# A change to a kernel

A Trainium2 kernel in Tile. Each change is traced through the code before it is run; then its result is given, and at the end why.

## The inputs

From the reference program:

~~~python
D_MODEL = 1024
BATCH = 1
SEQ = 1024
DEPTH = 1
HG_EXPAND = 128
HG_HEADS = D_MODEL // HG_EXPAND
HG_DK = HG_EXPAND
HG_DV = D_MODEL // HG_HEADS
HG_QK = HG_HEADS * HG_DK
HG_WIDTH = HG_HEADS * HG_DV
HG_CHUNK = 64
RET_HEADS = D_MODEL // 256
RET_DK = D_MODEL // RET_HEADS
RET_DV = 2 * RET_DK
RET_QK = RET_HEADS * RET_DK
RET_WIDTH = RET_HEADS * RET_DV
RET_CHUNK = 128
ROPE_BASE = 10000.0
D_FF = 4 * D_MODEL
DEEPNORM_ALPHA = (2 * DEPTH) ** 0.25
DEEPNORM_BETA = (8 * DEPTH) ** -0.25
LN_EPS = 1e-5
HEAD_NORM_EPS = 1e-6
ADA_SCALE = 0.1
IN_SIZES = (HG_QK, HG_QK, HG_WIDTH, HG_WIDTH,
            RET_QK, RET_QK, RET_WIDTH, RET_WIDTH,
            D_MODEL, D_MODEL)
IN_WIDTH = sum(IN_SIZES)
kernel_name = "hgrn2_retention_gated_hybrid_deepnorm_adaln"
_drawn_inputs = setup_inputs
def setup_inputs(seed: int = 0) -> dict:
    key = jax.random.key(seed)
    ks = jax.random.split(key, 20)
    f32 = jnp.float32
    def nrm(k, shape, scale):
        return jax.random.normal(k, shape, f32) * scale
    x = nrm(ks[0], (BATCH, SEQ, D_MODEL), 1.0)
    c = nrm(ks[1], (BATCH, D_MODEL), 1.0)
    positions = jnp.broadcast_to(jnp.arange(SEQ, dtype=jnp.int32), (BATCH, SEQ))
    lb_logits = nrm(ks[2], (DEPTH, HG_QK), 0.5)
    w_ada = nrm(ks[3], (DEPTH, D_MODEL, 6 * D_MODEL), ADA_SCALE * D_MODEL ** -0.5)
    b_ada = nrm(ks[4], (DEPTH, 6 * D_MODEL), 0.01)
    w_in = nrm(ks[5], (DEPTH, D_MODEL, IN_WIDTH), D_MODEL ** -0.5)
    w_pa = nrm(ks[6], (DEPTH, HG_WIDTH, D_MODEL), HG_WIDTH ** -0.5)
    w_pb = nrm(ks[7], (DEPTH, RET_WIDTH, D_MODEL), RET_WIDTH ** -0.5)
    w_o = nrm(ks[8], (DEPTH, D_MODEL, D_MODEL), DEEPNORM_BETA * D_MODEL ** -0.5)
    ln1_g = 1.0 + nrm(ks[9], (DEPTH, D_MODEL), 0.02)
    ln1_b = nrm(ks[10], (DEPTH, D_MODEL), 0.02)
    w_up = nrm(ks[11], (DEPTH, D_MODEL, D_FF), D_MODEL ** -0.5)
    b_up = nrm(ks[12], (DEPTH, D_FF), 0.02)
    w_down = nrm(ks[13], (DEPTH, D_FF, D_MODEL), DEEPNORM_BETA * D_FF ** -0.5)
    b_down = nrm(ks[14], (DEPTH, D_MODEL), 0.02)
    ln2_g = 1.0 + nrm(ks[15], (DEPTH, D_MODEL), 0.02)
    ln2_b = nrm(ks[16], (DEPTH, D_MODEL), 0.02)
    return {"x": x, "c": c, "positions": positions, "lb_logits": lb_logits,
            "w_ada": w_ada, "b_ada": b_ada, "w_in": w_in, "w_pa": w_pa, "w_pb": w_pb,
            "w_o": w_o, "ln1_g": ln1_g, "ln1_b": ln1_b, "w_up": w_up, "b_up": b_up,
            "w_down": w_down, "b_down": b_down, "ln2_g": ln2_g, "ln2_b": ln2_b}
def setup_inputs(seed=0):
    import zlib
    import numpy as np
    out = dict(_drawn_inputs(seed))
    spreads = {}
    factors = {'b_ada': 4.632,
     'ln1_g': 2.721,
     'ln1_b': 2.771,
     'b_up': 4.681,
     'b_down': 18.06,
     'ln2_g': 8.215,
     'ln2_b': 8.181}
    for name, (base, spread) in spreads.items():
        noise = np.random.default_rng([zlib.crc32(name.encode()), seed]).standard_normal(out[name].shape)
        drawn = base * np.exp(spread * noise) if base else spread * noise
        out[name] = __import__('jax').numpy.asarray(drawn.astype(out[name].dtype))
    for name, factor in factors.items():
        out[name] = (out[name] * factor).astype(out[name].dtype)
    return out
~~~

## The kernel

This version passes the check below. Parts that the changes do not touch are left out, as marked.

~~~python
import math
from contextlib import ExitStack
import numpy as np
import concourse.bass as bass
import concourse.tile as tile
from concourse import mybir
F32 = mybir.dt.float32
F32R = mybir.dt.float32r
I32 = mybir.dt.int32
U8 = mybir.dt.uint8
AF = mybir.ActivationFunctionType
ALU = mybir.AluOpType
PSUM = bass.MemoryType.PSUM
DRAM = bass.MemoryType.DRAM
P = 128
T = 1024
D = 1024
KT = D // P
HH = 8
RH = 4
DFF = 4 * D
FT = DFF // P
# ... lines 23 to 25 left out
C_HQ, C_HF, C_HI, C_HG = 0, 1024, 2048, 3072
C_RQ, C_RK, C_RV, C_RG = 4096, 5120, 6144, 8192
C_GA, C_GB = 10240, 11264
B_ADA, B_C, B_G1, B_B1, B_UP, B_LB = 0, 48, 56, 64, 72, 104
N_ROWS = 112
# ... lines 31 to 37 stand in the diff
N_MASK8 = P + 64 + 3 * 384
ADA_ORDER = [(s, g) for s in (S_GATE2, S_GATE1, S_SCALE2, S_SHIFT2) for g in range(4)]
H_DEFER = (3, 8)
H_ORDER = ((("hq", 0), ("hq", 1), ("hf", 0), ("hf", 1), ("hi", 0)), (("hi", 0), ("hq", 0), ("hf", 0), ("hq", 1), ("hf", 1)))
def constants():
# ... lines 43 to 50 left out
    lg = np.log1p(-np.exp2(np.float32(-5.0) - np.arange(RH, dtype=np.float32))).astype(np.float32)
# ... lines 52 to 60 left out
    for n, s in enumerate(H_SIZES):
        o = P + 64 + 192 * n
        half, quad = j // s % 4, j // (4 * s) == r // (2 * s)
        m[:, o:o + 64] = (half == r // s % 2 * 2) & quad
        m[:, o + 64:o + 128] = (half == 1) & quad
        m[:, o + 128:o + 192] = (half == 0) & quad
    return c, m
def weave(a, b, na, nb):
    da = db = False
    ia = ib = 0
    while not (da and db):
        if not da and (db or ia * nb <= ib * na):
            ia += 1
            da = next(a, a) is a
        elif not db:
            ib += 1
            db = next(b, b) is b
# ... lines 78 to 84 stand in the diff
    def tile(self, shape, dtype=F32, **kw):
        n, size = math.prod(shape[1:]), 1 if dtype == U8 else 4
        full = -(-n * size // LINE) * LINE // size
        if full == n:
            return self.pool.tile(list(shape), dtype, **kw)
        t = self.pool.tile([shape[0], full], dtype, **kw)[:, :n]
        return t if len(shape) == 2 else t.rearrange("p (a b) -> p a b", a=shape[1])
class Trunk:
    def __init__(self, ctx, tc, ins, out):
        self.ctx, self.tc, self.nc, self.i, self.out = ctx, tc, tc.nc, ins, out
# ... lines 95 to 97 left out
    def later(self, steps, fn):
        self.pend.append([steps, fn])
    def tick(self, flush=False):
        for p in self.pend:
            p[0] -= 1
        while self.pend and (flush or self.pend[0][0] <= 0):
            self.pend.pop(0)[1]()
    def uid(self, s):
        self.n += 1
        return f"{s}_{self.n}"
# ... lines 108 to 110 left out
    def ps(self, tag, shape=(P, 512)):
        bufs = {"d": 3, "a": 2, "b": 1, "c": 2}[tag]
        t = self.psum.tile([P, 512], F32, tag="ps_" + tag, bufs=bufs, name=self.uid("ps" + tag))
        return t[:shape[0], :shape[1]]
    def ut(self, dt=F32R, k=4):
        t = self.up.tile([P, 2048], dt, tag="U", bufs=N_LARGE, name=self.uid("U"))
        return t.rearrange("p (k t) -> p k t", k=k)
    def ublk(self, k, half):
        hi, lo = self.cb[("B11", "B12", "B21", "B22")[2 * (k // 4) + half]]
        return hi[:, k % 4], lo[:, k % 4]
    def split(self, hi, lo, src):
        self.nc.scalar.activation(hi, src, AF.Copy)
        self.nc.vector.tensor_tensor(lo, src, hi.bitcast(F32), op=ALU.subtract)
    def mm3(self, out, wh, wl, uh, ul, start, stop, more=False):
        mm = self.nc.tensor.matmul
        r = mm(out, wh, uh, start=start, stop=False, skip_group_check=more)
        mm(out, wh, ul, start=False, stop=False, skip_group_check=more)
        return r, mm(out, wl, uh, start=False, stop=stop, skip_group_check=more)
    def pieces(self, w, r0, c0):
        return [w[r0 + 512 * i:r0 + 512 * i + 512, c0:c0 + 256].rearrange("(k p) c -> p k c", p=P) for i in (0, 1)]
    def spec_T(self, w, r0, c0, key, place=("w", "w")):
        tiles = []
        for t in (0, 1):
            ops = []
            for i in (0, 1):
                src = (lambda a, t=t: a[:, :, t * P:(t + 1) * P])
# ... lines 137 to 142 left out
    def spec_1(self, ap, key, place="w"):
        return [ap], [(key, place, [((lambda d, a=ap: d if len(a.shape) == 2 else d.rearrange("p (k c) -> p k c", k=a.shape[1])), 0, (lambda a: a))])]
# ... lines 145 to 148 left out
    def specs_S(self, groups):
        V = self.nc.vector
        out, blocks = [], []
        for w, c0, key, inter in groups:
            blk = (lambda a, t, inter=inter: a[:, :, t::2] if inter else a[:, :, t * P:(t + 1) * P])
            st = {}
# ... lines 155 to 178 left out
    def build_stream(self, phases, early):
        self.w_tiles = []
        self.w_pcs = []
        for phase, specs in enumerate(phases):
            base = 0
            for pcs, tiles in specs:
                if pcs in ("next", "here"):
# ... lines 186 to 188 left out
                    continue
                base = len(self.w_pcs)
                self.w_pcs += pcs
                for key, place, ops in tiles:
                    self.w_tiles.append((early.get(key, phase), key, place, ops, list(range(base, base + len(pcs)))))
# ... lines 194 to 196 left out
        self.w_next = self.w_split = self.w_load = 0
    def _load_to(self, n):
        while self.w_load < min(n, len(self.w_pcs)):
            self._load(self.w_load)
            self.w_load += 1
# ... lines 202 to 208 stand in the diff
        while self.w_split < min(n, len(self.w_tiles)):
            phase, key, place, ops, ids = self.w_tiles[self.w_split]
            if phase > self.w_phase:
                return
            self._load_to(max(ids) + 3)
            raws = [self.w_raw[i] for i in ids]
            if place == "raw":
                self.w_done[self.w_split] = raws
                self.w_split += 1
                continue
            if place == "s":
                hi = self.sp.tile([P, 4, P], F32R, tag="bh", bufs=6, name=self.uid("bh"))
                lo = self.sp.tile([P, 4, P], F32R, tag="bl", bufs=6, name=self.uid("bl"))
# ... lines 222 to 225 left out
            if place == "U":
                t = self.ut(k=2)
                hi, lo = t[:, 0], t[:, 1]
            else:
                hi = self.wp.tile([P, 1024], F32R, tag="wh", bufs=3, name=self.uid("wh"))
                lo = self.wp.tile([P, 1024], F32R, tag="wl", bufs=3, name=self.uid("wl"))
# ... lines 232 to 235 left out
    def W(self, key, k=8, ahead=2):
        assert self.w_tiles[self.w_next][1] == key, (self.w_tiles[self.w_next][1], key)
        place = self.w_tiles[self.w_next][2]
        self._split_to(self.w_next + 1 + ahead)
        r = self.w_done.pop(self.w_next)
        self.w_next += 1
        if place in ("raw", "s"):
            return r
        hi, lo = r
        v = (lambda x: x.rearrange("p (k c) -> p k c", k=k))
        return v(hi), v(lo)
    def dense_T(self, wh, wl, half, rhs=None, tag="d"):
        rhs = rhs or self.ublk
        pd = self.ps(tag)
        for k in range(KT):
            uh, ul = rhs(k, half)
            self.mm3(pd, wh[:, k], wl[:, k], uh, ul, k == 0, k == KT - 1)
        return pd
    def combine(self, name, f):
        hi, lo = self.ut(), self.ut()
        self.cb[name] = (hi, lo)
        for j in (0, 2):
            self.split(hi[:, j:j + 2], lo[:, j:j + 2], f[:, j:j + 2])
            yield
    def combos(self, Bf, tp):
        V = self.nc.vector
        def sub(out, a, b):
            for j in (0, 2):
                V.tensor_tensor(out[:, j:j + 2], a[:, j:j + 2], b[:, j:j + 2], op=ALU.subtract)
        t1 = Bf["B11"]
        sub(t1, Bf["B12"], t1)
# ... lines 267 to 280 stand in the diff
        wh, wl = self.W(key + (name,), ahead=4)
        uh, ul = self.cb[cb]
        for k in range(4):
            self.mm3(pd, wh[:, k], wl[:, k], uh[:, k], ul[:, k], first and k == 0, k == 3, more=not first)
    def et(self):
        return self.ev.tile([P, 512], F32, tag="e", bufs=self.e_bufs, name=self.uid("e"))
    def keep(self, src):
        t = self.et()
        self.nc.scalar.activation(t, src, AF.Copy)
        return t
    def seven(self, groups):
        V = self.nc.vector
        Z = self.ps("c")
        self.product(Z, groups[0][0], "A12", "B21", True)
        for g, (key, use) in enumerate(groups):
# ... lines 296 to 299 left out
            X = self.ps("d")
# ... lines 301 to 303 left out
            Y = self.ps("a")
# ... lines 305 to 320 left out
    def consts(self):
# ... lines 322 to 327 left out
        rows = self.st.tile([P, P], F32, name="rows")
# ... lines 329 to 343 left out
        sg = self.small[:, 24:32]
        nc.scalar.activation(sg, c, AF.Sigmoid)
        self.cond = self.small[:, 32:40]
        nc.vector.tensor_tensor(self.cond, c, sg, op=ALU.mult)
        self.mod = cp.tile([P, 48], F32, name="mod")
        self.cols = cp.tile([P, P], F32, name="cols")
        self.rows = rows
# ... lines 351 to 364 left out
        self.lb = self.small[:, 56:64]
        nc.vector.tensor_tensor(self.lb, e, e, op=ALU.subtract)
# ... lines 367 to 381 left out
    def start(self):
        nc, i = self.nc, self.i
        st = self.st
# ... lines 385 to 387 left out
        Bf = {b: self.ut(F32) for b in blocks}
# ... lines 389 to 427 left out
        def turn(k, hf):
# ... lines 429 to 434 left out
            nc.scalar.activation(u, pt, AF.Identity,
                                 scale=self.mod[:, S_SCALE1 * 8 + k:S_SCALE1 * 8 + k + 1],
                                 bias=self.mod[:, S_SHIFT1 * 8 + k:S_SHIFT1 * 8 + k + 1])
# ... lines 438 to 443 left out
        wt = [self.W(("gb", 0, 0), ahead=0), self.W(("gb", 0, 1), ahead=0), self.W(("gb", 1, 0), ahead=0)]
        banks = [[self.ps("d"), self.ps("d")], [self.ps("d"), self.ps("a")], [self.ps("a"), self.ps("b")]]
# ... lines 446 to 462 left out
        for j, ((wh, wl), bk) in enumerate(zip(wt, banks)):
            for hf in (0, 1):
                self.mm3(bk[hf], wh[:, k], wl[:, k], *self.ublk(k, hf), False, True)
# ... lines 466 to 468 left out
        return banks, combos
    def start_end(self, banks, combos):
        nc = self.nc
        for m in range(4):
            if m == 3:
                wh, wl = self.W(("gb", 1, 1))
                banks.append([])
# ... lines 476 to 482 stand in the diff
    def use_gate(self, dst, silu):
        def use(m, half, src, bank):
            nc = self.nc
            t = self.et()
            nc.scalar.activation(t, src, AF.Sigmoid)
            if silu:
                nc.vector.tensor_tensor(t, t, src, op=ALU.mult)
            nc.gpsimd.dma_start(dst(m)[:, half * 512:half * 512 + 512], t)
        return use
    def use_turned(self, dst):
        kept = {}
        def use(m, half, src, bank):
            if m == 0:
                kept[half] = src
                return
            V = self.nc.vector
            sl = slice(half * 512, half * 512 + 512)
            pe, po = kept[half], src
            cos, sin = self.cos[:, sl], self.sin[:, sl]
            t = [self.et() for _ in range(3)]
            V.tensor_tensor(t[0], pe, cos, op=ALU.mult)
            V.tensor_tensor(t[1], pe, sin, op=ALU.mult)
            V.tensor_tensor(t[2], po, sin, op=ALU.mult)
            V.tensor_tensor(t[0], t[0], t[2], op=ALU.subtract)
            V.tensor_tensor(pe, po, cos, op=ALU.mult)
            V.tensor_tensor(t[1], t[1], pe, op=ALU.add)
            for e in (0, 1):
                self.nc.gpsimd.dma_start(dst[e * P:(e + 1) * P, sl], t[e])
# ... lines 511 to 522 left out
    def h_cols(self, p, what, hd):
# ... lines 524 to 526 left out
        wh, wl = self.W((what, p, hd))
# ... lines 528 to 532 left out
        for hf in (0, 1):
            sl = slice(hf * 512, hf * 512 + 512)
            pd = self.dense_T(wh, wl, hf)
# ... lines 536 to 541 left out
            else:
                sg = self.hp.tile([P, 512], F32, tag="sg", bufs=2, name=self.uid("sg"))
# ... lines 544 to 547 left out
    def h_values(self, p):
# ... lines 549 to 552 left out
        for t in range(8):
            pd = self.ps("d", (P, 256))
            for k in range(KT):
                wh, wl = w[k // 4]
# ... lines 557 to 562 left out
    def h_rec(self, p, hd):
# ... lines 564 to 568 left out
        V = nc.vector
# ... lines 570 to 583 left out
        X = self.hX
# ... lines 585 to 596 left out
            D2 = self.hp.tile([P, 2 * B], F32, tag=f"D{2 * ln + 1}", bufs=1, name=self.uid("D"))
            D4 = self.hp.tile([P, B], F32, tag=f"D{2 * ln + 2}", bufs=1, name=self.uid("D"))
# ... lines 599 to 627 left out
        for hf in (0, 1):
# ... lines 629 to 649 left out
                    ns = self.hp.tile([P, P], F32, tag="st", bufs=2, name=self.uid("st"))
# ... lines 651 to 661 left out
            rs = self.hp.tile([P, 4], F32, tag="rs", bufs=2, name=self.uid("rs"))
# ... lines 663 to 688 left out
                sg = self.hp.tile([P, 512], F32, tag="gate", bufs=2, name=self.uid("gate"))
# ... lines 690 to 692 left out
    def h_merge(self):
# ... lines 694 to 696 left out
            t = self.wr.tile([P, 1024], F32, tag="raw", bufs=4, name=self.uid("ohr"))
# ... lines 698 to 702 left out
        for m in range(KT):
            wh, wl = self.W(("pa", m // 2, m % 2))
            for hf in (0, 1):
                sl = slice(hf * 512, hf * 512 + 512)
                sg = self.rt("t", (P, 512), 4)
                nc.sync.dma_start(sg, self.ga_d[m][:, sl])
                pd = self.dense_T(wh, wl, hf, rhs)
# ... lines 710 to 712 left out
    def rotary(self):
        nc = self.nc
        V = nc.vector
        MAG = 12582912.0
        TWO_PI = 2.0 * math.pi
        def parts(v, bits):
# ... lines 719 to 732 left out
        W = 256
# ... lines 734 to 738 left out
        for s in range(T // W):
            cs = slice(s * W, (s + 1) * W)
# ... lines 741 to 761 left out
    def rt(self, tag, shape, bufs, dt=F32):
        return self.rp.tile(list(shape), dt, tag="r_" + tag, bufs=bufs, name=self.uid(tag))
    def r_qk(self, h):
        nc, V = self.nc, self.nc.vector
        st = self.rst[h] = {"q": [], "k": [], "kn": []}
        qh, ql = self.ut(), self.ut()
        nh, nl = self.ut(), self.ut()
        for hf in (0, 1):
            sl = slice(hf * 512, hf * 512 + 512)
            for what in ("rq", "rk"):
                res, t = [], []
                for e in (0, 1):
                    t.append(self.rt("t", (P, 512), 4))
                    nc.sync.dma_start(t[e], (self.rq_d if what == "rq" else self.rk_d)[h][e * P:(e + 1) * P, sl])
                    if what == "rq":
                        hi, lo = qh[:, 2 * hf + e], ql[:, 2 * hf + e]
                    else:
                        hi, lo = (self.rt(c, (P, 512), 2, F32R) for c in ("rkh", "rkl"))
# ... lines 780 to 796 left out
    def r_scores(self, h, hf):
        nc = self.nc
        st = self.rst[h]
# ... lines 800 to 802 left out
        for c in range(4):
            cs = slice(c * P, (c + 1) * P)
            for e in (0, 1):
                f, l = self.mm3(pa[:, cs], k[e][0][:, cs], k[e][1][:, cs], q[e][0][:, cs], q[e][1][:, cs], e == 0, e == 1)
                if e == 0 and prev is not None:
                    self.behind(f, prev)
            prev = l
        sf = self.rt("t", (P, 4, P), 4)
        nc.vector.tensor_tensor(sf, pa.rearrange("p (c i) -> p c i", c=4),
                                self.cst[:, K_CAUSAL:K_CAUSAL + P].unsqueeze(1).to_broadcast([P, 4, P]), op=ALU.mult)
        sh, sl = self.rt("sh", (P, 4, P), 2, F32R), self.rt("sl", (P, 4, P), 2, F32R)
        self.split(sh, sl, sf)
        st.setdefault("s", []).append((sh, sl))
# ... lines 816 to 822 stand in the diff
        for k in range(KT):
# ... lines 824 to 831 stand in the diff
        return hi, lo
# ... lines 833 to 839 stand in the diff
        of = [a[:, n] for a in (self.ut(F32), self.ut(F32)) for n in range(4)]
        for b in (0, 1):
            if b == 1:
                w = [self.W(("rv", h, b, 0), k=4), self.W(("rv", h, b, 1), k=4)]
            bs = slice(b * 256, b * 256 + 256)
            G = [self.ps("c", (P, 256)), self.ps("c", (P, 256))]
            gs = None
            v = early if b == 0 else [self.r_v(h, 0, w)]
            for n in range(8):
                if n < 7:
                    if n + 1 == len(v):
                        v.append(self.r_v(h, n + 1, w))
# ... lines 852 to 854 left out
                vh, vl = v[n]
                hf, c = n // 4, n % 4
                cs = slice(c * P, (c + 1) * P)
# ... lines 858 to 870 left out
                pairs = [(sh[:, c, :], vh), (sl[:, c, :], vh), (sh[:, c, :], vl)]
                if n > 0:
                    for e in (0, 1):
                        qh, ql = st["q"][hf][e]
                        gh, gl = gs[e]
                        pairs += [(qh[:, cs], gh), (ql[:, cs], gh), (qh[:, cs], gl)]
                for i, (l, r) in enumerate(pairs):
                    mm(po, l, r, start=i == 0, stop=i == len(pairs) - 1)
                gs = ns
                nc.scalar.activation(of[n][:, bs], po, AF.Copy, scale=self.cst[:, K_OSC + h * 8 + n:K_OSC + h * 8 + n + 1])
                if b == 1:
                    self.r_norm(h, n, of[n])
                self.tick()
# ... lines 884 to 894 stand in the diff
        self.later(4, lambda: self.r_out(h, n, of))
    def r_out(self, h, n, of):
        nc = self.nc
        pb = self.ps("a")
        for e in range(4):
            nc.tensor.transpose(pb[:, e * P:(e + 1) * P], of[:, e * P:(e + 1) * P], self.ident)
        ot = self.rt("ot", (P, 4, P), 2)
        nc.scalar.activation(ot, pb.rearrange("p (e t) -> p e t", e=4), AF.Copy)
        nc.gpsimd.dma_start(self.or_d[h].rearrange("(e p) t -> p e t", p=P)[:, :, n * P:(n + 1) * P], ot)
    def ada_group(self, sec, g):
        raws = self.W(("ada", sec, g))
        acc = self.rp.tile([P, 256], F32, tag="adacc", bufs=4, name=self.uid("acc"))
        for k in range(KT):
            self.ada_step(acc, raws[k // 4][:, k % 4, :], k, k == 0)
        if sec in (S_SHIFT2, S_SCALE2):
            self.later(3, lambda: self.ada_cols(acc, sec, 2 * g, 2, 1.0 if sec == S_SCALE2 else 0.0, self.ps("a", (P, 2))))
        else:
            self.later(3, lambda: self.ada_row(acc, sec, g))
    def ada_row(self, acc, sec, g):
        nc = self.nc
        pr = self.ps("a", (1, 256))
        nc.tensor.matmul(pr, self.ones, acc, start=True, stop=True)
        br = self.rp.tile([1, 256], F32, tag="brow", bufs=2, name=self.uid("brow"))
        nc.sync.dma_start(br, self.i["b_ada"][0:1, sec * D + 256 * g:sec * D + 256 * g + 256])
        nc.vector.scalar_tensor_tensor(br, pr, 1.0, br, op0=ALU.add, op1=ALU.add)
# ... lines 920 to 926 stand in the diff
        for hf in (0, 1):
            sl = slice(hf * 512, hf * 512 + 512)
            nc.vector.tensor_tensor(on[:, sl], on[:, sl], rg[:, sl], op=ALU.mult)
            self.split(o[:, 0, sl], o[:, 1, sl], on[:, sl])
        return o[:, 0], o[:, 1]
    def r_merge_acc(self, h, mp, os, halves, key, ahead):
        nc, V = self.nc, self.nc.vector
        wh, wl = self.W(key, k=4, ahead=ahead)
        for j in (0, 1):
            m = 2 * mp + j
            ms = slice(j * P, (j + 1) * P)
            for hf in halves:
                sl = slice(hf * 512, hf * 512 + 512)
# ... lines 940 to 944 left out
                pd = self.ps("d")
                for e in range(4):
                    self.mm3(pd, wh[:, e, ms], wl[:, e, ms], os[e][0][:, sl], os[e][1][:, sl], e == 0, e == 3)
                ya = self.y[hf](m // 4)[:, m % 4]
                if h == 0:
                    nc.scalar.activation(ya, pd, AF.Copy)
                else:
                    V.tensor_tensor(ya, ya, pd, op=ALU.add)
                if h == RH - 1:
                    V.tensor_tensor(ya, ya, gb, op=ALU.mult)
                    nc.gpsimd.tensor_tensor(ya, ya, y1, op=ALU.add)
    def row(self, pool, ap, tag):
# ... lines 957 to 967 stand in the diff
    def out_proj(self):
        nc, V, i = self.nc, self.nc.vector, self.i
        op = self.op
        s2, h2 = self.mod[:, S_SCALE2 * 8:S_SCALE2 * 8 + 8], self.mod[:, S_SHIFT2 * 8:S_SHIFT2 * 8 + 8]
        g1 = self.row(op, self.g_d[S_GATE1], "g1")
        xts = []
        def x_rows(t):
            xts.append(op.tile([P, D], F32, tag="xt", bufs=2, name=self.uid("xt")))
            nc.sync.dma_start(xts[t], i["x"][t * P:(t + 1) * P, :])
# ... lines 977 to 984 stand in the diff
            RA = self.row(op, i["ln1_g"], "RA")
            RB = self.row(op, i["ln1_b"], "RB")
            V.tensor_scalar(RA, RA, ALPHA, None, op0=ALU.mult)
            for j in range(2):
                js = slice(j * 512, j * 512 + 512)
                tt = op.tile([P, D], F32, tag="zp", bufs=1, name=self.uid("rb"))
                t0, t1 = tt[:, :512], tt[:, 512:]
                nc.sync.dma_start(t0, self.g_d[S_GATE2][:, js].to_broadcast([P, 512]))
                nc.sync.dma_start(t1, i["b_down"][:, js].to_broadcast([P, 512]))
                V.tensor_tensor(t0, t0, t1, op=ALU.mult)
                V.scalar_tensor_tensor(RB[:, js], RB[:, js], ALPHA, t0, op0=ALU.mult, op1=ALU.add)
            return A, B, RA, RB
        def y_parts(t):
            yh = self.wp.tile([P, 8, P], F32R, tag="wh", bufs=3, name=self.uid("yh"))
            yl = self.wp.tile([P, 8, P], F32R, tag="wl", bufs=3, name=self.uid("yl"))
            for q in (0, 1):
                ks = slice(4 * q, 4 * q + 4)
                self.split(yh[:, ks], yl[:, ks], self.y[t // 4](q)[:, :, t % 4 * P:t % 4 * P + P])
            return yh, yl
        ys = y_parts(0)
        for t in range(8):
            yh, yl = ys
            if t < 7:
# ... lines 1008 to 1014 stand in the diff
                for k in range(KT):
# ... lines 1016 to 1024 stand in the diff
                x_rows(t + 2)
            self.tick()
            if t == 0:
                cf = coefs()
            self.later(1, lambda t=t, z=z: self.out_second(t, z, *cf))
            if t == 6:
                self._split_to(self.w_next + 1)
        self.tick(True)
        drain(self.u2)
    def out_second(self, t, z, A, B, RA, RB):
        nc, V = self.nc, self.nc.vector
        hf, tl = t // 4, t % 4
        ts = slice(tl * P, (tl + 1) * P)
# ... lines 1038 to 1040 left out
        for q in (0, 1):
# ... lines 1042 to 1044 left out
            for k in range(4):
                kk = 4 * q + k
                nc.scalar.activation(self.u2f[f"B{q + 1}{hf + 1}"][:, k, ts], pt[:, k * P:(k + 1) * P], AF.Identity,
                                     scale=A[:, kk:kk + 1], bias=B[:, kk:kk + 1])
        zp = self.op.tile([P, D], F32, tag="zp", bufs=1, name=self.uid("zp"))
        V.tensor_tensor(zp, z, RA, op=ALU.mult)
        V.tensor_tensor(zp, zp, RB, op=ALU.add)
        nc.gpsimd.dma_start(self.z2_d[t], zp)
        if t == 3:
            self.u2 = self.second_parts(0)
        elif t > 3:
            next(self.u2, None)
    def second_parts(self, hf):
# ... lines 1058 to 1150 stand in the diff
    k.up = k.pool("u", "left")
    k.cp = k.pool("const", "left")
    k.wr = k.pool("raw", "left")
    k.psum = k.pool("psum", space=PSUM)
    k.dp = k.pool("dram", space=DRAM)
    dt = lambda name, n, rows=P: [k.dp.tile([rows, T], F32, name=f"{name}{j}") for j in range(n)]
    k.oh_d, k.hg_d = dt("oh_d", HH), dt("hg_d", HH)
# ... lines 1158 to 1164 stand in the diff
    w_in = ins["w_in"]
    kept = []
    for p in range(4):
        kept.append((("hg", p), C_HG + 256 * p, k.use_gate(lambda m, p=p: k.hg_d[2 * p + m], True)))
    light = []
    for h in range(RH):
        for j in (0, 1):
            light.append((("rg", h, j), C_RG + 512 * h + 256 * j,
# ... lines 1173 to 1182 left out
    first = [k.spec_T(w_in, 0, C_GB + 256 * m, ("gb", m)) for m in (0, 1)]
# ... lines 1184 to 1191 left out
    for h in range(RH):
        for b in (0, 1):
            plain.append(k.spec_N(w_in, 0, C_RV + 512 * h + 256 * b, ("rv", h, b)))
            for s, g in ADA_ORDER[4 * h + 2 * b:4 * h + 2 * b + 2]:
                c0 = s * D + 256 * g
                pcs = [ins["w_ada"][512 * i:512 * i + 512, c0:c0 + 256].rearrange("(k p) c -> p k c", p=P) for i in (0, 1)]
                plain.append((pcs, [(("ada", s, g), "raw", None)]))
    for m in range(4):
        plain.append(k.spec_T(ins["w_pa"], 0, 256 * m, ("pa", m)))
    for h in range(RH):
        for hv in (0, 1) if h == RH - 1 else (0,):
            for mp in range(4):
                w = ins["w_pb"][512 * h:512 * h + 512, 256 * mp:256 * mp + 256].rearrange("(k p) c -> p k c", p=P)
                plain.append(k.spec_1(w, ("pb", h, mp, hv)))
                if h == RH - 1:
# ... lines 1207 to 1217 stand in the diff
        with ExitStack() as sx:
            k.wp = k.pool("w0", "left", sx)
            with ExitStack() as s:
                k.st = k.pool("start", "right", s)
                begun = k.start()
            k.sp = k.pool("s", "right", sb)
            k.w_phase = 1
            k.start_end(*begun)
        with ExitStack() as se:
            k.ev = k.pool("ev", "left", se)
            k.rp = k.pool("rot", "left", se)
            k.e_bufs = 12
            k.cos = k.rp.tile([P, T], F32, name="cos")
# ... lines 1231 to 1234 left out
    k.wp = k.pool("w", "left", sw)
    k.w_phase = 2
    with ExitStack() as s:
        k.hp = k.pool("h", "right", s)
        drain(k.reload())
        X = k.ut(F32)
# ... lines 1241 to 1244 left out
        k.hq = [k.up.tile([P, 2048], F32, tag="U", bufs=N_LARGE, name=f"hq{j}")[:, :1536].rearrange("p (w b) -> p w b", w=3)
                for j in (0, 1)]
# ... lines 1247 to 1256 left out
        for _ in k.h_merge():
            k.tick()
    k.wo = []
    with ExitStack() as sy:
# ... lines 1261 to 1275 left out
        with ExitStack() as s:
            k.op = k.pool("op", "right", s)
            k.out_proj()
    with ExitStack() as sh:
        k.w_phase = 3
        k.sp = k.pool("s2", "right", sh)
        with ExitStack() as s:
            k.tp = k.pool("tf", "right", s)
            drain(k.second_parts(1))
            k.up_plain()
            drain(k.combos(k.u2f, k.tp))
        sw.close()
# ... lines 1288 to 1297 stand in the diff
    import concourse.bacc as bacc
    from concourse.bass_utils import run_bass_kernel_spmd
    nc = bacc.Bacc("TRN2", target_bir_lowering=False, num_devices=1)
    arrays, aps = {}, {}
    def put(name, a):
        a = np.ascontiguousarray(a)
        arrays[f"in_{name}"] = a
        aps[name] = nc.dram_tensor(f"in_{name}", a.shape, mybir.dt.from_np(a.dtype), kind="ExternalInput").ap()
    for name in _INS:
        a = np.asarray(inputs[name])
        if name == "x" or name.startswith("w_"):
            a = a.reshape(a.shape[1:])
# ... lines 1310 to 1319 left out
~~~

## The check

Each version is built for the chip and then run in the instruction-level simulator with its race detector on. The run must end, and the outputs must be finite and agree with the reference within bounds. A version can fail by a data race, a semaphore race, a deadlock, NaN or inf, wrong values, a read of memory that it has not written, or a refusal by the build. The simulator fills memory that was never written with NaN and refuses most reads of bytes that still belong to an earlier tile. Tile gives a tile its slot at its first write; tiles of one tag take their slots in the order in which the code first writes them, while other ready work may be reordered; a deadlock over slots is found when the kernel is built.

## Change 1, to the kernel above

~~~diff
--- before.py
+++ after.py
@@ -31,7 +31,7 @@
 S_SHIFT1, S_SCALE1, S_GATE1, S_SHIFT2, S_SCALE2, S_GATE2 = range(6)
 K_ID, K_CAUSAL, K_THETA, K_VSC, K_OSC = 0, 128, 256, 257, 289
 N_CONST = 321
-TAIL = 7
+DOWN_TAIL = 6
 N_LARGE = 14
 H_SIZES = (2, 8, 32)
 N_MASK = P + 64 + 3 * 192
@@ -78,7 +78,7 @@
 def drain(g):
     for _ in g:
         pass
-LINE = 128
+LINE = 256
 class Pool:
     def __init__(self, pool):
         self.pool = pool
@@ -202,7 +202,7 @@
     def _load(self, i):
         ap = self.w_pcs[i]
         t = self.wr.tile([P, 1024], F32, tag="raw", bufs=4, name=self.uid("raw"))
-        v = t if len(ap.shape) == 2 else t.rearrange("p (k c) -> p k c", k=ap.shape[1])
+        v = t[:, :ap.shape[1]] if len(ap.shape) == 2 else t.rearrange("p (k c) -> p k c", k=ap.shape[1])
         self.nc.sync.dma_start(v, ap)
         self.w_raw[i] = v
     def _split_to(self, n):
@@ -267,14 +267,14 @@
         yield
         yield from self.combine("T1", t1)
         yield "T1"
-        t2 = tp.tile([P, 4, 512], F32, tag="tf", bufs=2, name=self.uid("tf"))
-        sub(t2, Bf["B22"], t1)
         t3 = Bf["B12"]
         sub(t3, Bf["B22"], t3)
-        yield from self.combine("T2", t2)
-        t4 = tp.tile([P, 4, 512], F32, tag="tf", bufs=2, name=self.uid("tf"))
+        t2 = Bf["B22"]
+        sub(t2, t2, t1)
+        t4 = tp.tile([P, 4, 512], F32, tag="tf", bufs=1, name=self.uid("tf"))
         sub(t4, Bf["B21"], t2)
         yield
+        yield from self.combine("T2", t2)
         yield from self.combine("T3", t3)
         yield from self.combine("T4", t4)
     def product(self, pd, key, name, cb, first):
@@ -476,7 +476,7 @@
             for hf in (0, 1):
                 if m == 3:
                     banks[3].append(self.dense_T(wh, wl, hf))
-                sg = self.wp.tile([P, 512], F32, tag="gate", bufs=1, name=self.uid("gate"))
+                sg = self.wp.tile([P, 512], F32, tag="gate", bufs=2, name=self.uid("gate"))
                 nc.scalar.activation(sg, banks[m][hf], AF.Sigmoid)
                 nc.gpsimd.dma_start(self.gb_d[m][:, hf * 512:hf * 512 + 512], sg)
         drain(combos)
@@ -816,7 +816,7 @@
     def behind(self, a, b):
         self.tc.add_manual_dep(a.ins, b.ins.name, mybir.DependencyInfo(mybir.DependencyClass.NoSync, mybir.DependencyReason.DATA),
                                reason="accumulation groups of one bank in turn")
-    def r_v(self, h, t, w):
+    def r_v(self, h, t, w, to=None):
         nc = self.nc
         pd = self.ps("d", (P, 256))
         tk = slice(t % 4 * P, (t % 4 + 1) * P)
@@ -824,8 +824,7 @@
             wh, wl = w[k // 4]
             uh, ul = self.ublk(k, t // 4)
             self.mm3(pd, uh[:, tk], ul[:, tk], wh[:, k % 4], wl[:, k % 4], k == 0, k == KT - 1)
-        hi = self.rt("vh", (P, 256), 3, F32R)
-        lo = self.rt("vl", (P, 256), 3, F32R)
+        hi, lo = to or (self.rt("vh", (P, 256), 3, F32R), self.rt("vl", (P, 256), 3, F32R))
         sc = self.cst[:, K_VSC + h * 8 + t:K_VSC + h * 8 + t + 1]
         nc.scalar.activation(hi, pd, AF.Copy, scale=sc)
         nc.vector.scalar_tensor_tensor(lo, pd, sc, hi.bitcast(F32), op0=ALU.mult, op1=ALU.subtract)
@@ -833,7 +832,11 @@
     def r_head(self, h):
         nc, V = self.nc, self.nc.vector
         w = [self.W(("rv", h, 0, 0), k=4), self.W(("rv", h, 0, 1), k=4)]
-        early = [self.r_v(h, 0, w), self.r_v(h, 1, w)]
+        if h == 0:
+            t = self.ut(k=8)
+            early = [self.r_v(h, n, w, (t[:, 2 * n], t[:, 2 * n + 1])) for n in range(4)]
+        else:
+            early = [self.r_v(h, n, w) for n in (0, 1)]
         yield from self.r_qk(h)
         st = self.rst[h]
         mm = nc.tensor.matmul
@@ -884,11 +887,10 @@
                 yield
     def r_norm(self, h, n, of):
         nc, V = self.nc, self.nc.vector
-        b6 = self.rt("b6", (P, 6), 2)
-        mv = self.rt("mv", (P, 2), 2)
+        stat = self.rt("stat", (P, 16), 2)
+        b6, mv, rs = stat[:, 0:6], stat[:, 8:10], stat[:, 12:13]
         V.bn_stats(b6, of)
         V.bn_aggr(mv, b6)
-        rs = self.rt("rs", (P, 1), 2)
         V.tensor_scalar(rs, mv[:, 1:2], HEAD_EPS, None, op0=ALU.add)
         nc.gpsimd.tensor_tensor(rs, rs, self.mhalf[:, :1], op=ALU.pow)
         V.tensor_scalar(of, of, mv[:, 0:1], rs, op0=ALU.subtract, op1=ALU.mult)
@@ -920,7 +922,7 @@
         nc.gpsimd.dma_start(self.g_d[sec][0:1, 256 * g:256 * g + 256], br)
     def r_merge_gate(self, h, e):
         nc = self.nc
-        on, rg = (self.mp.tile([P, T], F32, tag=c, bufs=2, name=self.uid(c)) for c in ("onr", "rgr"))
+        on, rg = (self.wr.tile([P, T], F32, tag="raw", bufs=4, name=self.uid(c)) for c in ("onr", "rgr"))
         nc.sync.dma_start(on, self.or_d[h][e * P:(e + 1) * P, :])
         nc.sync.dma_start(rg, self.rg_d[h][e * P:(e + 1) * P, :])
         o = self.ut(k=2)
@@ -957,11 +959,10 @@
         t = pool.tile([P, D], F32, tag=tag, bufs=1, name=self.uid(tag))
         self.nc.sync.dma_start(t, ap.to_broadcast([P, D]))
         return t
-    def norm_stats(self, pool, b6):
+    def norm_stats(self, stat):
         nc, V = self.nc, self.nc.vector
-        mv = pool.tile([P, 2], F32, tag="mv", bufs=2, name=self.uid("mv"))
-        rs = pool.tile([P, 1], F32, tag="rs", bufs=2, name=self.uid("rs"))
-        V.bn_aggr(mv, b6)
+        mv, rs = stat[:, 16:18], stat[:, 20:21]
+        V.bn_aggr(mv, stat[:, 0:12].rearrange("p (c s) -> p c s", c=2))
         V.tensor_scalar(rs, mv[:, 1:2], LN_EPS, None, op0=ALU.add)
         nc.gpsimd.tensor_tensor(rs, rs, self.mhalf[:, :1], op=ALU.pow)
         return mv, rs
@@ -977,8 +978,8 @@
         x_rows(0)
         x_rows(1)
         def coefs():
-            A = op.tile([P, 8], F32, name="u2A")
-            B = op.tile([P, 8], F32, name="u2B")
+            AB = op.tile([P, 16], F32, name="u2AB")
+            A, B = AB[:, 0:8], AB[:, 8:16]
             V.tensor_tensor(A, self.cols[:, B_G1:B_G1 + 8], s2, op=ALU.mult)
             V.tensor_tensor(B, self.cols[:, B_B1:B_B1 + 8], s2, op=ALU.mult)
             V.tensor_tensor(B, B, h2, op=ALU.add)
@@ -1008,7 +1009,7 @@
                 ys = y_parts(t + 1)
             xt = xts[t]
             z = op.tile([P, D], F32, tag="z", bufs=2, name=self.uid("z"))
-            b6 = op.tile([P, 2, 6], F32, tag="b6", bufs=2, name=self.uid("b6"))
+            stat = op.tile([P, 32], F32, tag="stat", bufs=2, name=self.uid("stat"))
             for ch in (0, 1):
                 cs = slice(ch * 512, ch * 512 + 512)
                 po = self.ps("d")
@@ -1016,9 +1017,9 @@
                     self.mm3(po, yh[:, k], yl[:, k], self.wo[k][0][:, 0, cs], self.wo[k][1][:, 0, cs], k == 0, k == KT - 1)
                 V.tensor_tensor(z[:, cs], po, g1[:, cs], op=ALU.mult)
                 V.scalar_tensor_tensor(z[:, cs], xt[:, cs], ALPHA, z[:, cs], op0=ALU.mult, op1=ALU.add)
-                V.bn_stats(b6[:, ch, :], z[:, cs])
-            mv, rs = self.norm_stats(op, b6)
-            nm = op.tile([P, 1], F32, tag="nm", bufs=2, name=self.uid("nm"))
+                V.bn_stats(stat[:, 6 * ch:6 * ch + 6], z[:, cs])
+            mv, rs = self.norm_stats(stat)
+            nm = stat[:, 24:25]
             V.scalar_tensor_tensor(nm, mv[:, 0:1], -1.0, rs, op0=ALU.mult, op1=ALU.mult)
             nc.scalar.activation(z, z, AF.Identity, scale=rs, bias=nm)
             if t < 6:
@@ -1058,93 +1059,166 @@
         for q in (0, 1):
             b = f"B{q + 1}{hf + 1}"
             yield from self.combine(b, self.u2f[b])
-    def use_square(self, j):
+    def keep_h(self, j, name, t):
+        self.nc.gpsimd.dma_start(self.h_d[j][name], t)
+    def use_square(self, j, tile, last):
+        V = self.nc.vector
+        h = {}
         def use(m, half, src, bank):
             nc = self.nc
             i = 2 * j + m
-            t = self.et()
+            t = tile() if bank else src
             nc.scalar.activation(t, src, AF.Relu, bias=self.cols[:, B_UP + i:B_UP + i + 1])
             nc.scalar.activation(t, t, AF.Square)
-            nc.gpsimd.dma_start(self.h_d[i][:, half * 512:half * 512 + 512], t)
+            h[(half, m)] = t
+            name = f"L{half + 1}{m + 1}"
+            if name != "L21":
+                self.keep_h(j, name, t)
+            if name == "L21":
+                h["S3"] = tile()
+                V.tensor_tensor(h["S3"], h[(0, 0)], t, op=ALU.subtract)
+                self.keep_h(j, "S3", h["S3"])
+            elif name == "L22":
+                s1, s2 = h[(1, 0)], tile()
+                V.tensor_tensor(s1, s1, t, op=ALU.add)
+                self.keep_h(j, "S1", s1)
+                V.tensor_tensor(s2, s1, h[(0, 0)], op=ALU.subtract)
+                self.keep_h(j, "S2", s2)
+                h["S2"] = s2
+            if (m, half) == last:
+                s4 = tile()
+                V.tensor_tensor(s4, h[(0, 1)], h["S2"], op=ALU.subtract)
+                self.keep_h(j, "S4", s4)
         return use
     def up_plain(self):
-        nc = self.nc
         wt = [self.W(("up", 0, t)) for t in (0, 1)]
+        tile = lambda: self.tp.tile([P, 512], F32, tag="relu", bufs=4, name=self.uid("relu"))
+        use = self.use_square(0, tile, (1, 1))
         for half in (0, 1):
             for m in (0, 1):
-                pd = self.dense_T(*wt[m], half)
-                t = self.wp.tile([P, 512], F32, tag="relu", bufs=1, name=self.uid("relu"))
-                nc.scalar.activation(t, pd, AF.Relu, bias=self.cols[:, B_UP + m:B_UP + m + 1])
-                nc.scalar.activation(t, t, AF.Square)
-                nc.gpsimd.dma_start(self.h_d[m][:, half * 512:half * 512 + 512], t)
-    def h_load(self, hf, m):
-        t = self.hp.tile([P, 512], F32, tag="hr", bufs=3, name=self.uid("hr"))
-        self.nc.sync.dma_start(t, self.h_d[m][:, hf * 512:hf * 512 + 512])
-        return t
-    def down_all(self):
+                use(m, half, self.dense_T(*wt[m], half), True)
+    def down_seven(self):
         nc, V, i = self.nc, self.nc.vector, self.i
         fp = self.fp
-        h = {0: self.h_load(0, 0), 1: self.h_load(0, 1)}
-        for hf in (0, 1):
-            banks = [[self.ps("d"), self.ps("d")], [self.ps("d"), self.ps("a")],
-                     [self.ps("a"), self.ps("b")], [self.ps("c"), self.ps("c")]]
-            lead = FT if hf == 0 else FT - TAIL
-            if hf == 1:
-                hend = [self.ut() for _ in range(4)]
-            last = []
-            for m in range(FT):
-                near = hf == 1 and m >= lead - 3
-                wh, wl = self.W(("dn", hf, m), k=1, ahead=min(m - lead + 8, 6) if near else 2)
-                n = hf * FT + m
-                if n + 2 < 2 * FT:
-                    h[n + 2] = self.h_load((n + 2) // FT, (n + 2) % FT)
-                if m < lead:
-                    hh = self.hp.tile([P, 512], F32R, tag="hh", bufs=3, name=self.uid("hh"))
-                    hl = self.hp.tile([P, 512], F32R, tag="hl", bufs=3, name=self.uid("hl"))
-                else:
-                    hh, hl = (hend[(m - lead) // 2][:, 2 * ((m - lead) % 2) + e] for e in (0, 1))
-                self.split(hh, hl, h.pop(n))
-                if n == 2:
-                    g2 = self.row(fp, self.g_d[S_GATE2], "g2")
-                    lg = self.row(fp, i["ln2_g"], "l2g")
-                    lb = self.row(fp, i["ln2_b"], "l2b")
-                self.tick()
-                if m >= lead:
-                    last.append((m, hh, hl, wh, wl))
-                    continue
-                for t in range(4):
-                    for ch in (0, 1):
-                        self.down(banks, t, ch, hh, hl, wh, wl, m)
-            for t in range(4):
-                z = fp.tile([P, D], F32, tag="z", bufs=4, name=self.uid("z"))
-                for ch in (0, 1):
-                    for m, hh, hl, wh, wl in last:
-                        self.down(banks, t, ch, hh, hl, wh, wl, m)
-                    cs = slice(ch * 512, ch * 512 + 512)
-                    V.tensor_tensor(z[:, cs], banks[t][ch], g2[:, cs], op=ALU.mult)
-                fin = lambda t=4 * hf + t, z=z: self.final_norm(t, z, lg, lb)
-                if hf == 0:
-                    self.later(3 + 4 * t, fin)
-                else:
-                    fin()
-    def final_norm(self, t, z, lg, lb):
-        nc, V, fp = self.nc, self.nc.vector, self.fp
-        zp = fp.tile([P, D], F32, tag="zp", bufs=1, name=self.uid("zp"))
-        nc.sync.dma_start(zp, self.z2_d[t])
-        b6 = fp.tile([P, 2, 6], F32, tag="b6", bufs=2, name=self.uid("b6"))
-        halves = [slice(ch * 512, ch * 512 + 512) for ch in (0, 1)]
-        for ch, cs in enumerate(halves):
-            V.tensor_tensor(z[:, cs], z[:, cs], zp[:, cs], op=ALU.add)
-            V.bn_stats(b6[:, ch, :], z[:, cs])
-        mv, rs = self.norm_stats(fp, b6)
-        for cs in halves:
-            V.scalar_tensor_tensor(z[:, cs], z[:, cs], mv[:, 0:1], lg[:, cs], op0=ALU.subtract, op1=ALU.mult)
-            V.scalar_tensor_tensor(z[:, cs], z[:, cs], rs, lb[:, cs], op0=ALU.mult, op1=ALU.add)
-            nc.sync.dma_start(self.out[t * P:(t + 1) * P, cs], z[:, cs])
-    def down(self, banks, t, ch, hh, hl, wh, wl, m):
-        ts = slice(t * P, (t + 1) * P)
-        cs = slice(ch * 512, ch * 512 + 512)
-        self.mm3(banks[t][ch], hh[:, ts], hl[:, ts], wh[:, 0, cs], wl[:, 0, cs], m == 0, m == FT - 1)
+        banks = {"Y": [self.ps(c) for c in "aacc"], "X": [self.ps(c) for c in "dddb"]}
+        J = FT // 2
+        stages = ((("L12", "R21", "Y", True), ("L11", "R11", "X", True)),
+                  (("S1", "T1", "Y", True), ("S2", "T2", "X", False)),
+                  (("S4", "R22", "Y", False), ("S3", "T3", "X", False)),
+                  (("L22", "T4", "X", False),))
+        seq = [(s, j, p) for s, st in enumerate(stages) for j in range(J) for p in range(len(st))]
+        t2 = [self.ut(F32) for _ in range(J // 4)]
+        T2 = [t2[j // 4][:, j % 4] for j in range(J)]
+        loaded, parts, raws = {}, {}, {}
+        def load(n):
+            s, j, p = seq[n]
+            t = loaded[n] = self.hp.tile([P, 512], F32, tag="hr", bufs=4, name=self.uid("hr"))
+            nc.sync.dma_start(t, self.h_d[j][stages[s][p][0]])
+        def prepare(n):
+            s, j, p = seq[n]
+            left, right = stages[s][p][:2]
+            if n + 3 < len(seq) and n + 3 not in loaded:
+                load(n + 3)
+            if p == 0 and s < 3:
+                raws[j] = self.W(("dn", s, j))
+            r = raws.get(j)
+            tmp = lambda: self.hp.tile([P, 512], F32, tag="tf", bufs=2, name=self.uid("tf"))
+            if right == "R21":
+                src = r[0][:, 1]
+            elif right == "R11":
+                src = r[0][:, 0]
+            elif right == "T1":
+                src = self.t1 = tmp()
+                V.tensor_tensor(src, r[0][:, 512:], r[0][:, :512], op=ALU.subtract)
+            elif right == "T2":
+                src = T2[j]
+                V.tensor_tensor(src, r[1], self.t1, op=ALU.subtract)
+            elif right == "R22":
+                src = r[0][:, 1]
+            elif right == "T3":
+                src = tmp()
+                V.tensor_tensor(src, r[0][:, 1], r[0][:, 0], op=ALU.subtract)
+                V.tensor_tensor(T2[j], r[1], T2[j], op=ALU.subtract)
+            else:
+                src = T2[j]
+            u = self.ut()
+            self.split(u[:, 0], u[:, 1], loaded.pop(n))
+            self.split(u[:, 2], u[:, 3], src)
+            parts[n] = u
+        def multiply(n, tts, last):
+            s, j, p = seq[n]
+            bank, first = stages[s][p][2:]
+            u = parts[n]
+            for tt in tts:
+                ts = slice(tt * P, tt * P + P)
+                self.mm3(banks[bank][tt], u[:, 0, ts], u[:, 1, ts], u[:, 2], u[:, 3], first and j == 0, j == J - 1,
+                         more=not first)
+        rows = [fp.tile([P, D], F32, name=f"row{t}") for t in range(8)]
+        stats = fp.tile([P, 8, 32], F32, name="stats")
+        lo, up = slice(0, 512), slice(512, 1024)
+        consts = {}
+        def first_part(t, cs, bank=None):
+            z = rows[t][:, cs]
+            V.tensor_tensor(z, z if bank is None else bank, consts["g2"][:, cs], op=ALU.mult)
+            zp = fp.tile([P, 512], F32, tag="zp", bufs=3, name=self.uid("zp"))
+            nc.sync.dma_start(zp, self.z2_d[t][:, cs])
+            V.tensor_tensor(z, z, zp, op=ALU.add)
+            V.bn_stats(stats[:, t, 6 * (cs.start // 512):6 * (cs.start // 512) + 6], z)
+        def second_part(t):
+            mv, rs = self.norm_stats(stats[:, t])
+            for cs in (lo, up):
+                z = rows[t][:, cs]
+                V.scalar_tensor_tensor(z, z, mv[:, 0:1], consts["lg"][:, cs], op0=ALU.subtract, op1=ALU.mult)
+                V.scalar_tensor_tensor(z, z, rs, consts["lb"][:, cs], op0=ALU.mult, op1=ALU.add)
+                nc.sync.dma_start(self.out[t * P:(t + 1) * P, cs], z)
+        def keep(bank, t, cs):
+            nc.scalar.activation(rows[t][:, cs], bank, AF.Copy)
+        def add(bank, t, cs):
+            V.tensor_tensor(rows[t][:, cs], rows[t][:, cs], bank, op=ALU.add)
+        AHEAD = 5
+        for n in range(3):
+            load(n)
+        for n in range(AHEAD):
+            prepare(n)
+        later = []
+        for n, (s, j, p) in enumerate(seq):
+            if n + AHEAD < len(seq):
+                prepare(n + AHEAD)
+            if n == 4:
+                for name, ap in (("g2", self.g_d[S_GATE2]), ("lg", i["ln2_g"]), ("lb", i["ln2_b"])):
+                    consts[name] = self.row(fp, ap, name)
+            if s == 3 and j >= J - DOWN_TAIL:
+                if j == J - 1:
+                    for tt in range(4):
+                        for m in range(n - DOWN_TAIL + 1, n + 1):
+                            multiply(m, (tt,), True)
+                        first_part(4 + tt, lo, banks["X"][tt])
+                        second_part(4 + tt)
+                continue
+            multiply(n, range(4), j == J - 1)
+            if n % 2 and later:
+                later.pop(0)()
+            if j < J - 1:
+                continue
+            for tt in range(4):
+                X, Y = banks["X"][tt], banks["Y"][tt]
+                if (s, p) == (0, 0):
+                    keep(Y, tt, lo)
+                elif (s, p) == (0, 1):
+                    add(X, tt, lo)
+                    later.append(lambda tt=tt: first_part(tt, lo))
+                elif (s, p) == (1, 0):
+                    keep(Y, 4 + tt, up)
+                elif (s, p) == (1, 1):
+                    keep(X, tt, up)
+                elif (s, p) == (2, 0):
+                    add(Y, tt, up)
+                    later.append(lambda tt=tt: first_part(tt, up))
+                elif (s, p) == (2, 1):
+                    add(X, 4 + tt, up)
+                    later.append(lambda tt=tt: first_part(4 + tt, up))
+            if (s, p) == (2, 1):
+                later += [lambda tt=tt: second_part(tt) for tt in range(4)]
 def build(ctx, tc, ins, out):
     k = Trunk(ctx, tc, ins, out)
     k.pool("edge", "right").pool.tile([P, 24], F32, name="edge")
@@ -1158,7 +1232,8 @@
     k.or_d, k.rg_d = dt("or_d", RH, 512), dt("rg_d", RH, 512)
     k.rq_d, k.rk_d = dt("rq_d", RH, 256), dt("rk_d", RH, 256)
     k.ga_d, k.gb_d, k.y1_d = dt("ga_d", KT), dt("gb_d", KT), dt("y1_d", KT)
-    k.h_d = dt("h_d", FT)
+    k.h_d = [{c: k.dp.tile([P, 512], F32, name=f"h_d{j}{c}") for c in ("L11", "L12", "L22", "S1", "S2", "S3", "S4")}
+             for j in range(FT // 2)]
     k.b12_d = k.dp.tile([P, 2048], F32, name="b12_d")
     k.z2_d = [k.dp.tile([P, D], F32, name=f"z2_d{t}") for t in range(8)]
     k.g_d = {s: k.dp.tile([1, D], F32, name=f"g_d{s}") for s in (S_GATE1, S_GATE2)}
@@ -1207,11 +1282,17 @@
                     kk = 4 * hv + mp
                     plain.append(k.spec_1(ins["w_o"][kk * P:(kk + 1) * P, :], ("wo", kk), "U"))
     plain.append(k.spec_T(ins["w_up"], 0, 0, ("up", 0)))
-    ups = [(("up", j), k.use_square(j)) for j in range(1, 16)]
+    ups = [(("up", j), k.use_square(j, k.et, (1, 0))) for j in range(1, 16)]
     rest = k.specs_S([(ins["w_up"], 256 * key[1], key, False) for key, _ in ups])
-    for hf in (0, 1):
-        for m in range(FT):
-            rest.append(k.spec_1(ins["w_down"][m * P:(m + 1) * P, :], ("dn", hf, m), "U"))
+    wd = ins["w_down"]
+    two = lambda j, cs: wd[256 * j:256 * j + 256, cs].rearrange("(k p) c -> p k c", p=P)
+    lo, up = slice(0, 512), slice(512, 1024)
+    for st in range(3):
+        for j in range(FT // 2):
+            pcs = {0: [two(j, lo)],
+                   1: [wd[256 * j:256 * j + P, :], wd[256 * j + P:256 * j + 256, up]],
+                   2: [two(j, up), wd[256 * j + P:256 * j + 256, lo]]}[st]
+            rest.append((pcs, [(("dn", st, j), "raw", None)]))
     sevens = k.specs_S([(w_in, c0, key, key[0] in ("rq", "rk")) for key, c0, _ in kept])
     k.build_stream([first, sevens, plain, rest], {("hq", 0, 0): 1})
     with ExitStack() as sb:
@@ -1288,10 +1369,10 @@
         k.hp = k.pool("hparts", "left")
         with ExitStack() as se:
             k.ev = k.pool("ev2", "left", se)
-            k.e_bufs = 11
+            k.e_bufs = 14
             drain(k.seven(ups))
     k.fp = k.pool("ffn", "left")
-    k.down_all()
+    k.down_seven()
 _INS = ["x", "c", "positions", "lb_logits", "w_ada", "b_ada", "w_in", "w_pa", "w_pb", "w_o", "ln1_g", "ln1_b",
         "w_up", "b_up", "w_down", "b_down", "ln2_g", "ln2_b"]
 def kernel(**inputs):
~~~

### Trace

1. Hunks in order.
   - `TAIL` becomes `DOWN_TAIL = 6`; `LINE` goes 128→256, so small SBUF tiles pad to 256 bytes.
   - `_load`: 2-D pieces write `t[:, :ap.shape[1]]`.
   - `combos`: T2 is formed in place in B22, and tag `tf` drops to one slot.
   - `start_end`: `gate` gets two slots.
   - `r_v`/`r_head`: for h 0, four early value tiles sit in one U tile.
   - `r_norm`, `norm_stats`, `coefs`, `out_proj`: small tiles merge into `stat` and `AB`.
   - `r_merge_gate`: tiles move to tag `raw`.
   - `use_square`, `up_plain`: write seven DRAM blocks per j.
   - `down_seven` replaces `down_all`; `h_d`, the weight specs and `e_bufs` follow.

2. `combos`. T3 is `B22 - B12` before B22 is overwritten, then `sub(t2, t2, t1)`, then T4 = B21 − T2. Could B22 still be needed raw? In the second use, `drain(k.second_parts(1))` has already split B22 in code order. In the start phase the deciding lines are left out. U count at T3, with cb of B12 free: 6 cb + T1 2 + T2 2 + B12 raw 1 = 11 of 14, then T3 makes 13. T4 takes its two after raw B12 is released, reaching exactly 14. It fits.

3. `r_head(0)`. `t` holds 8×256 F32R, 8 KiB, one U slot. U load: cb 8, t 1, q and n 4 makes 13; the first `of` tile makes 14 at n = 0. The second `of` tile is first written at n = 4, after `v[3]` was consumed at n = 3, which releases `t`. The list: len 4 means the append starts at n = 3 with index 4. It holds; what h_rec still owns at that time is in lines left out.

4. `r_merge_gate` on `raw`. After any split, two pieces are loaded ahead (`max(ids) + 3`), leaving two of four slots for `on` and `rg`. Their readers are the multiply and split just below, which need no later weight. No cycle shows.

5. `stat` tiles. Columns 0:12, 16:18, 20:21 and 24:25 are disjoint; in `r_norm` 0:6, 8:10, 12:13. Both bn_stats halves precede `bn_aggr` in `out_proj`. Clean there.

6. `up_plain`, tag `relu`, four slots. First writes: L11, L12, L21, S3, L22, S2, S4. L22 takes S3's slot after its DMA; S2 takes L22's after S1 and the store; S4 takes L11's after S2 read it. No deadlock. For the seven form, `last` is (1, 0), so L12 must come after L22; that order is in lines left out.

7. Algebra of `down_seven`. X = L11·R11, then S2·T2, S3·T3, L22·T4. Y = L12·R21, restarted with S1·T1, then S4·R22. T4 = R21 − T2, so adding is the right sign. C11 = Y + X after stage 0. C12 = X(U2) + Y(P5+P3). C22 = P5 + X after stage 2. C21 = X at the end. `start` is set only with `first and j == 0`, so later stages accumulate onto set bits; the Trainium skill states that a matmul without `first_mm` adds where the bit is set. Banks: a 2, c 2, d 3, b 1 = 8, each tile a whole bank.

8. Loads and weights. `prepare(n)` loads n+3, so n..n+3 are outstanding, four `hr` slots. Weight keys ("dn", s, j) come in the order W asks for them. Stage 1: `r[0]` is [P,1024], `r[1]` is [P,512], cut by the new `_load`. U: six parts plus four T2 tiles = 10 of 14. `self.t1` is read by the next prepare, before another T1. Good.

9. Space at the end. hparts 4+2 tiles of 2 KiB = 12 KiB; ffn: rows 32, stats 1, zp 6, three const rows 12 = 51 KiB; total 63 KiB. During the ups: hparts 12 + ev2 28 + s2's bh and bl 24 = 64 KiB, the same 12 + 28 = 40 as the former 18 + 22. ffn is opened after `sh` closes, so it is no tighter.

10. The queue `later`: is every entry run? J = 32 // 2 = 16. Stage 0 covers n 0..31, stage 1 32..63, stage 2 64..95, stage 3 n = 96 + j up to 111. The pop is `if n % 2 and later: later.pop(0)()`, and it stands after the tail's `continue`.
    - n = 31 appends four `first_part(tt, lo)`, after that trip's pop; popped at 33, 35, 37, 39. Empty.
    - n = 94 (stage 2, p 0, j 15) appends four `first_part(tt, up)`.
    - n = 95 pops one, then appends four `first_part(4 + tt, up)` and four `second_part(tt)`: 3 + 4 + 4 = 11.
    - Stage 3: `j >= J - DOWN_TAIL` is j ≥ 10, so only j 0..9, n 96..105, reach the pop. Odd n: 97, 99, 101, 103, 105, five pops.
    - Left: 11 − 5 = 6.

11. Which six? The five pops run `first_part` up for rows 1, 2, 3, 4, 5. Left are `first_part(6, up)`, `first_part(7, up)` and `second_part(0..3)`. Does anything drain them? The j = 15 branch calls only `multiply`, `first_part(4 + tt, lo, ...)` and `second_part(4 + tt)`, then `continue`. The function ends after `later += [...]`, and `build` ends with `k.down_seven()`; no line there empties the list, and a closure in a local list is never called otherwise.

12. Consequence. `second_part(6)` runs `norm_stats(stats[:, 6])`, whose `V.bn_aggr(mv, stat[:, 0:12]...)` reads columns 0..11. Columns 0..5 come from the lo part; columns 6..11 are written only by `first_part(6, up)`, which never runs. `stats` is a fresh tile in `ffn`, opened where ev2 and earlier pools lay, with no memset. So the read meets never-written bytes or an earlier tile's bytes, on every schedule. Row 7 is the same. Besides, output rows 0..511 get no DMA at all, since `second_part(0..3)` is dropped.

13. Weighing. Steps 2 to 9 leave only unseen lines as minor risks. Step 11 is certain: the queue has 11 entries and five turns. The first thing met in execution should be the `bn_aggr` on row 6's unwritten statistics, a refused read, ahead of any comparison of the unwritten output, which would be NaN. The forecast is a failure by a read of memory not written.

Verdict before the run: it reads memory that it has not written, or goes out of bounds (chance of passing: 4 in 100).

### Result

The version read memory that it had not written, or went out of bounds.

~~~text
RuntimeError: Attempt to read data for sbuf tensor stats_19061 (id: 2605) accessed memory that's potentially conflicting with
  - bh_3352_18884 (line 89, 
~~~

## Trying a fix

Steps 10 to 12 found this fault: `stats_19061` is the `stats` tile whose row 6 `bn_aggr` reads unwritten. `bh_3352_18884` is an earlier `bh` tile, made through line 89; the message is cut there. The six remaining closures must run before `second_part(6)`.

~~~diff
--- before.py
+++ after.py
@@ -1190,4 +1190,6 @@
             if s == 3 and j >= J - DOWN_TAIL:
                 if j == J - 1:
+                    while later:
+                        later.pop(0)()
                     for tt in range(4):
                         for m in range(n - DOWN_TAIL + 1, n + 1):
~~~

At n = 111 the loop empties the six entries in order, so the up halves of rows 6 and 7 and their statistics exist before the tail norms, and rows 0 to 3 are stored. It reuses the same `zp` slots and takes no space. The X banks for these entries were already copied or added. The remaining risk is a second fault in the down stages or earlier left-out lines that the first one hid. Chance of passing: 88 in 100.

The patched version passed the check.

The run confirms that emptying `later` at n = 111, before the tail's direct calls, cures the fault; no second one showed in the check, and the patched version was not run on a chip. Row 6 in the cause is a deduction, since the message names no row. The try puts the need too strictly: only `first_part(6, up)` must run before `second_part(6)`, and `first_part(7, up)` before `second_part(7)`, while `second_part(0..3)` need only run at some point. All six leftover closures now run in one lump; by the printed code n = 106, the first tail trip, would also serve, though that was not run.

## Why change 1 failed

The deciding rule comes from the code: a queued closure acts only when popped. The check's rule on an earlier tile's bytes produces the message. Before the change, `final_norm` ran `V.bn_stats` on both halves of a row and then `norm_stats` in one call, so no reader could come without its writer. A chip (not run) would be harmed: rows 6 and 7 use stale statistics, and output rows 0 to 511 get no DMA.

The trace in hindsight. Steps 10 and 11 decided it and hold under a recount; step 12 followed them to the read. Steps 2, 3 and 6 leaned partly on left-out lines (raw B22 in the start phase, U tiles held by `h_rec`, the order of the seven form). Step 4 goes too far with "after any split": the two tiles of a `spec_T` entry share two pieces, so after the first of them is split these two and the two loaded ahead can fill all four `raw` slots. Where `r_merge_gate` is called is also in lines left out. The patched version keeps all four as they were and passes, so those doubts are settled for the check. The loss of `second_part(0..3)`, named in step 12, is gone from it as well.

To carry over. When a change defers work into a local queue popped inside a loop, count entries against the trips that reach the pop, with every `continue` above it, and check that the last producer runs before its reader.
